# A change to a kernel

A Trainium2 kernel in raw Bass. Each change is traced through the code before it is run; then its result is given, and at the end why.

## The inputs

From the reference program:

~~~python
D_MODEL = 1024
BATCH = 1
SEQ = 512
DEPTH = 2
N_MIXERS = 2
N_POOL_LAYERS = (DEPTH + 1) // 2
N_MLA_LAYERS = DEPTH // 2
POOL_WINDOWS = (2, 4, 8, 16)
N_POOL_GROUPS = len(POOL_WINDOWS)
POOL_GROUP = D_MODEL // N_POOL_GROUPS
N_HEADS = D_MODEL // 128
QK_NOPE_DIM = 128
QK_ROPE_DIM = 64
V_HEAD_DIM = 128
Q_LORA_RANK = 3 * D_MODEL // 8
KV_LORA_RANK = D_MODEL // 8
QK_HEAD_DIM = QK_NOPE_DIM + QK_ROPE_DIM
ROPE_THETA = 10000.0
Q_BLOCK = 128
D_FF = ((8 * D_MODEL // 3 + 255) // 256) * 256
RMS_EPS = 1e-6
DEPTH_2 = 1
N_MIXERS_2 = 4
QBLOCK = 128
NORM_EPS = 1e-6
NEG_BIG = -1e30
F32 = jnp.float32
DA_HEADS = 8
DA_HEAD_DIM = 64
DA_IN_WIDTH = 3 * DA_HEADS * 2 * DA_HEAD_DIM
NSA_HEADS = 16
NSA_KV_GROUPS = 2
NSA_HEAD_DIM = 64
NSA_QBLOCK = 64
CMP_BLOCK = 32
CMP_STRIDE = 16
CMP_HIDDEN = 256
SEL_BLOCK = 64
N_SELECT = 8
WINDOW = 512
NSA_IN_WIDTH = NSA_HEADS * NSA_HEAD_DIM + 6 * NSA_KV_GROUPS * NSA_HEAD_DIM + 3 * NSA_HEADS
GDN_HEADS = 8
GDN_HEAD_DIM = 128
def setup_inputs(seed=0):
    out = dict(first_inputs(seed))
    for name, value in second_inputs(seed + 1).items():
        if name != "x":
            out[name + "_2"] = value
    return out
def setup_inputs(seed=0):
    import zlib
    import numpy as np
    out = dict(_drawn_inputs(seed))
    spreads = {}
    factors = {'mla_q_norm': 8.0,
     'mla_kv_norm': 6.359,
     'norm_ffn_2': 3.616,
     'da_q_norm_2': 3.797,
     'da_k_norm_2': 3.41,
     'da_subln_2': 3.66,
     'moe_b_group_2': 4.746,
     'moe_b_router_2': 7.007}
    for name, (base, spread) in spreads.items():
        noise = np.random.default_rng([zlib.crc32(name.encode()), seed]).standard_normal(out[name].shape)
        drawn = base * np.exp(spread * noise) if base else spread * noise
        out[name] = jnp.asarray(drawn.astype(out[name].dtype))
    for name, factor in factors.items():
        out[name] = (out[name] * factor).astype(out[name].dtype)
    return out
~~~

## The kernel

This version passes the check below. Parts that the changes do not touch are left out, as marked.

~~~python
from contextlib import ExitStack
from dataclasses import dataclass
import numpy as np
import concourse.bass as bass
from concourse import mybir
F32 = mybir.dt.float32
F32R = mybir.dt.float32r
I32 = mybir.dt.int32
U32 = mybir.dt.uint32
ALU = mybir.AluOpType
ACT = mybir.ActivationFunctionType
AX_X = mybir.AxisListType.X
P = 128
S = 512
T = S // P
# ... lines 16 to 18 left out
FC = F // P
# ... lines 20 to 40 left out
ERAW = 8
EUNITS = E * EU
# ... lines 43 to 69 left out
class NormSems:
# ... lines 71 to 78 left out
    lo: object
# ... lines 80 to 88 left out
PLAIN = 1
QUARTERED = FC - 2 * PLAIN
# ... lines 91 to 94 left out
TOKENS = {0: (0, 0), 2: (1, 0), 4: (1, 1)}
TURNED_SUMS = {1: 0, 3: 1, 5: 2, 6: 3}
# ... lines 97 to 118 left out
    earlier = np.arange(G)[None, :] < np.arange(G)[:, None]
# ... lines 120 to 135 left out
def build_program(nc, stream, experts, x, positions, gains, rows, lams, router, consts, band, out, moe_rows):
    ctx = ExitStack()
    with ctx:
# ... lines 139 to 150 left out
        PS = ctx.enter_context(nc.psum_tensor("PS", [P, 8, 512], F32))
# ... lines 152 to 159 left out
        AH = sb("AH", [P, C, S], F32R)
        AL = sb("AL", [P, C, S], F32R)
# ... lines 162 to 186 left out
        def split_hi(act, u, turn=0, at=0):
# ... lines 188 to 190 left out
            act.activation(unit_home(WH, u, at), raw[:, u % SLOTS, :], ACT.Copy).then_inc(unit_hi, 1)
# ... lines 192 to 199 left out
        def keep_busy(pe, bank, n, some=None):
            some = AL[:, 3, :] if some is None else some
            for _ in range(n):
                pe.matmul(PS[:, bank, :], some[:, 0:P], some[:, 0:512], start=True, stop=True)
        def square_tile(act, b, n, t, junk=None):
            act.wait_ge(b.added, n + 1)
            if junk is None:
# ... lines 207 to 218 left out
        def gain_tile(dve, b, n, t, rows_g, row):
            invert_tile(dve, b, n, t)
            if n >= 2:
                dve.wait_ge(b.turned, n - 1)
            dve.scalar_tensor_tensor(rows_g[:, n % 2, :], X[:, t, :], rstd[:, t:t + 1], row[:, :], ALU.mult,
                                     ALU.mult).then_inc(b.gained, 1)
        def turn_tile(pe, b, n, t, rows_g):
            pe.wait_ge(b.gained, n + 1)
            for c in range(C):
                mm = pe.transpose(PS[:, 2 * t + c // 4, (c % 4) * P:(c % 4 + 1) * P], rows_g[:, n % 2, c * P:(c + 1) * P],
                                  ident)
            mm.then_inc(b.turned, 1)
        def tile_banks(t):
            return PS[:, 2 * t:2 * t + 2, :].rearrange("p a (b s) -> p (a b) s", s=P)
        def tile_hi(act, b, n, t):
            act.wait_ge(b.turned, n + 1)
            act.activation(AH[:, :, t * P:(t + 1) * P], tile_banks(t), ACT.Copy).then_inc(b.hi, 1)
        def tile_lo(dve, b, n, t):
            dve.wait_ge(b.hi, n + 1)
            dve.tensor_tensor(AL[:, :, t * P:(t + 1) * P], tile_banks(t), AH[:, :, t * P:(t + 1) * P].bitcast(F32),
                              ALU.subtract).then_inc(b.lo, 1)
        def rejoin_tile(dve, b, rejoined, HF, t):
            cols = slice(t * P, t * P + P)
# ... lines 242 to 247 stand in the diff
        def through_latent_attention(held):
            tile_here = [sem(f"x_tile{t}_here") for t in range(T)]
            gains_here = sem("gains_here")
            consts_here = sem("consts_here")
            tables_here = sem("pool_tables_here")
            row_here = sem("pool_row_here")
            ffn_row_here = sem("ffn_row_here")
            copied = sem("constants_copied")
            warmed = sem("warmed")
            scaled = sem("pool_scaled")
            pooled = sem("pooled")
            p_hi = sem("pooled_hi")
            p_lo = sem("pooled_lo")
            w_scaled = sem("pool_w_scaled")
            w_hi = sem("pool_w_hi")
            mixed = sem("pool_mixed")
            b = norm_sems("n0")
            f = norm_sems("n1")
            v = norm_sems("n2")
            down_made = sem("f0_tile_made")
            mix_row_here = sem("mla_mix_row_here")
            mla_row_here = sem("mla_row_here")
            rope_in = sem("rope_in")
# ... lines 271 to 274 left out
            with nc.Block() as block, ExitStack() as tmp:
# ... lines 276 to 292 left out
                memory = hidden_memory("f0", tmp, 112, 112)
                rejoined = sem("f0rejoined")
# ... lines 295 to 312 left out
                def _(act):
# ... lines 314 to 324 left out
                                       scale=1.0 / D).then_inc(b.rooted, 1)
                    def pooled_hi(t):
                        act.wait_ge(pooled, t + 1)
                        act.activation(AH[:, :, t * P:(t + 1) * P], tile_banks(t), ACT.Copy).then_inc(p_hi, 1)
                    pooled_hi(0)
                    act.wait_ge(gains_here, 16)
                    act.wait_ge(w_scaled, 1)
                    for c in range(C):
                        w = slice(c * 256, (c + 1) * 256)
                        act.activation(unit_home(WH, 0, ASIDE)[:, w], raw[:, 0, w], ACT.Copy,
                                       scale=gain_col("mix0", c)).then_inc(unit_hi if c == C - 1 else w_hi, 1)
                    for t in range(1, T):
                        pooled_hi(t)
                    split_hi(act, 1, at=ASIDE)
                    act.wait_ge(consts_here, 16)
                    square_tile(act, f, 0, 0)
                    root_tile_eps(act, f, 0, 0)
                    square_tile(act, f, 1, 1)
                    root_tile_eps(act, f, 1, 1)
                    tile_hi(act, f, 0, 0)
                    tile_hi(act, f, 1, 1)
                    square_tile(act, f, 2, 2)
                    root_tile_eps(act, f, 2, 2)
                    split_hi(act, 2, at=ASIDE)
# ... lines 349 to 355 stand in the diff
                    dve.memset(warm[:, :].bitcast(F32), 1.0).then_inc(warmed, 1)
                    def scale_tile(t):
                        invert_tile(dve, b, t, t)
                        dve.tensor_scalar(xs[:, t, :], X[:, t, :], rstd[:, t:t + 1], None, ALU.mult).then_inc(scaled, 1)
                    for t in range(T - 1):
                        scale_tile(t)
                    def pooled_lo(t):
                        dve.wait_ge(p_hi, t + 1)
                        dve.tensor_tensor(AL[:, :, t * P:(t + 1) * P], tile_banks(t),
                                          AH[:, :, t * P:(t + 1) * P].bitcast(F32), ALU.subtract).then_inc(p_lo, 1)
                    dve.wait_ge(unit_landed[0], 16)
                    dve.wait_ge(row_here, 16)
                    w4 = raw[:, 0, :].rearrange("p (g k d) -> p g k d", g=4, k=2)
                    dve.tensor_tensor(w4, w4, scale_row[:, :].rearrange("p (g d) -> p g d", g=4).unsqueeze(2)
                                      .broadcast_to([P, 4, 2, 256]), ALU.mult).then_inc(w_scaled, 1)
                    scale_tile(T - 1)
                    pooled_lo(0)
                    for c in range(C):
                        w = slice(c * 256, (c + 1) * 256)
                        if c == C - 1:
                            dve.wait_ge(unit_hi, 1)
                        else:
                            dve.wait_ge(w_hi, c + 1)
                        ins = dve.scalar_tensor_tensor(unit_home(WL, 0, ASIDE)[:, w], raw[:, 0, w], gain_col("mix0", c),
# ... lines 380 to 405 left out
                    rejoin_tile(dve, f, rejoined, memory[5], 0)
                    rejoin_tile(dve, f, rejoined, memory[5], 1)
# ... lines 408 to 415 left out
                def _(pe):
# ... lines 417 to 448 left out
                    pe.wait_ge(f.lo, 1)
# ... lines 450 to 453 left out
                swiglu(block, "f0", U_FFN0, silu, memory, f, rejoined,
# ... lines 455 to 523 left out
        def hidden_memory(tag, where, before_sums, before_hidden):
            with ExitStack() as gone:
                if before_sums:
                    sb(tag + "sums_gap", [P, before_sums], F32, gone)
                TH = sb(tag + "TH", [P, 4, 4, 256], F32R, gone)
                with ExitStack() as soon:
                    TF = sb(tag + "TF", [P, 4, 4, 256], F32, soon)
                TL = sb(tag + "TL", [P, 4, 4, 256], F32R, gone)
# ... lines 532 to 534 left out
            FH = sb(tag + "FH", [P, FC, S], F32R, where)
            with ExitStack() as gone:
                HF = sb(tag + "HF", [P, FC, S], F32, gone)
            FL = sb(tag + "FL", [P, FC, S], F32R, where)
            return TH, TF, TL, part, FH, HF, FL
        def swiglu(block, tag, u0, silu, memory, entered, rejoined, meanwhile, leave):
            TH, TF, TL, part, FH, HF, FL = memory
# ... lines 542 to 546 left out
            plain_made = sem(tag + "plain_made")
# ... lines 548 to 552 left out
            m_made = sem(tag + "m_made")
# ... lines 554 to 559 left out
            rejoin = HF[:, 14:22, :]
# ... lines 561 to 571 left out
            def sum_at(k, s):
                if isinstance(s, int) and s == 0:
                    return HF[:, 6 + k, :].rearrange("p (c n) -> p c n", c=4)
                return plain[:, k // 2, 0:4, 256 + P * (k % 2):256 + P * (k % 2) + P]
            def landed(engine, s, odd):
                if isinstance(s, int):
                    engine.wait_ge(unit_landed[slot_of(odd)], 16 * ((u0 + 2 * PLAIN + s) // SLOTS + 1))
                else:
                    engine.wait_ge(unit_landed[slot_of(odd)],
                                   8 * (s - odd) + 16 * ((u0 + 2 * PLAIN + odd) // SLOTS + 1))
            def weight_sum(engine, k, s, odd):
                a11, a12, a21, a22 = (weights_of(odd, f, h) for f in range(2) for h in range(2))
                x, y, op = ((a21, a22, ALU.add), (sum_at(0, s), a11, ALU.subtract),
                            (a12, sum_at(1, s), ALU.subtract), (a11, a21, ALU.subtract))[k]
                if not (isinstance(s, int) and s == 0):
                    engine.wait_ge(q_lo, 7 * s - 7 + SUM_OF[k] + 1)
                if k == 0 or k == 3:
                    landed(engine, s, odd)
                else:
                    engine.wait_ge(summed, 4 * s + k)
                engine.tensor_tensor(sum_at(k, s), x, y, op).then_inc(summed, 1)
# ... lines 593 to 598 left out
            def output(odd, i, f_half, half):
# ... lines 600 to 602 left out
                if isinstance(i, int):
                    return HF[:, 2 * i + f_half, cols]
                return HF[:, bass.ds(2 * i + f_half, 1), cols].rearrange("p a s -> p (a s)")
# ... lines 606 to 613 left out
            def _(pool):
                pool.sem_inc(h_made, 2 * PLAIN)
            @block.sync
            def _(sp):
                for k in range(2, 2 * PLAIN + 2):
                    load_unit(sp, u0 + k)
                with nc.sync.Fori(1, n - PLAIN + 1) as i:
                    for k in range(2):
                        sp.wait_ge(q_lo, 14 * i + 7 * k - 7)
                        sp.dma_start(raw[:, slot_of(k), :], stream[bass.ds(2 * i + u0 + 2 * PLAIN + k, 1), :, :]
# ... lines 624 to 629 left out
            def _(pe):
# ... lines 631 to 634 left out
                        mm = product(pe, PS[:, to, tokens], WH[:, slot, w], WL[:, slot, w],
                                     AH[:, c, tokens], AL[:, c, tokens], c == 0, c == C - 1)
                    return mm
                for half in range(2):
                    tokens = slice(half * 256, half * 256 + 256)
                    pe.wait_ge(entered.lo, 2 * half + 2)
                    for part, name, made in ((0, "gate", gate_made), (1, "up", up_made)):
                        pe.wait_ge(unit_lo, u0 + part + 1)
                        for k in range(2):
                            mm = pair(part, k, tokens, 2 * part + k)
                            if half:
                                mm.then_inc(unit_used if k else made, 1)
                            elif (name, k) in meanwhile:
                                meanwhile[name, k](pe)
                def shake(bank, n):
                    for _ in range(n):
                        pe.matmul(PS[:, bank, 256:384], AL[:, 3, 0:P], AL[:, 3, 0:P], start=True, stop=True)
                def quarter_product(q, s, odd, to, start, stop):
                    for c in range(4):
                        if q in TURNED_SUMS:
                            hi, lo = TH[:, TURNED_SUMS[q], c, :], TL[:, TURNED_SUMS[q], c, :]
                        else:
                            hi, lo = (tokens_of(x, *TOKENS[q])[:, c, :] for x in (AH, AL))
# ... lines 658 to 663 stand in the diff
                        s = 2 * i - 2 * PLAIN + odd
                        pe.wait_ge(c_made, 4 * s + 4)
                        if odd:
                            pe.wait_ge(plain_made, 2)
                        pe.wait_ge(q_lo, 7 * s + 1)
                        quarter_product(0, s, odd, 0, True, True)
                        pe.wait_ge(t_lo, 1)
                        pe.wait_ge(q_lo, 7 * s + 2)
                        quarter_product(1, s, odd, 2, True, True)
                        pe.wait_ge(q_lo, 7 * s + 3)
                        quarter_product(2, s, odd, 1, True, True)
                        pe.wait_ge(t_lo, 2)
                        pe.wait_ge(q_lo, 7 * s + 4)
                        pe.wait_ge(copied, 4 * s + 1)
                        quarter_product(3, s, odd, 0, False, True)
                        pe.wait_ge(q_lo, 7 * s + 5)
                        pe.wait_ge(copied, 4 * s + 2)
                        quarter_product(4, s, odd, 2, False, True)
                        pe.wait_ge(t_lo, 3)
                        pe.wait_ge(q_lo, 7 * s + 6)
                        quarter_product(5, s, odd, 3, True, True)
                        pe.wait_ge(t_lo, 4)
                        pe.wait_ge(q_lo, 7 * s + 7)
# ... lines 687 to 696 left out
            def _(act):
                def quarter_hi(q, s, odd):
                    if q in SUMMED:
                        act.wait_ge(summed, 4 * s + SUMMED[q] + 1)
                    else:
                        landed(act, s, odd)
                    act.activation(quarter(WH, q), source(q, s, odd), ACT.Copy).then_inc(q_hi, 1)
                def sum_hi(k):
                    act.wait_ge(rejoined, T + k + 1)
                    act.activation(TH[:, k, :, :], t_plain(k), ACT.Copy).then_inc(t_hi, 1)
                def copy_out(k, odd, to):
                    act.activation(part[:, k, :], bank(odd, to), ACT.Copy).then_inc(copied, 1)
                def plain_silu(k):
                    if k:
                        act.wait_ge(unit_used, u0 + 1)
                    else:
                        act.wait_ge(gate_made, 1)
                    act.activation(silu[:, k, :], PS[:, k, :], ACT.Silu).then_inc(silu_made, 1)
                def down_hi(half):
                    u = u0 + 2 * n
                    w = slice(half * D, half * D + D)
                    act.wait_ge(unit_landed[u % SLOTS], 16 * (u // SLOTS + 1))
                    return act.activation(WH[:, u % SLOTS, w], raw[:, u % SLOTS, w], ACT.Copy)
                def silu_half(f_half, s):
                    act.wait_ge(c_made, 4 * s + (12 if f_half else 10))
                    act.activation(silu[:, f_half, :], silu[:, f_half, :], ACT.Silu).then_inc(silu_made, 1)
# ... lines 723 to 737 stand in the diff
                        silu_half(1, s - 1)
                    if following is not None:
                        act.wait_ge(m_made, 7 * s + 3)
                        quarter_hi(2, following, 1 - odd)
                    else:
# ... lines 743 to 750 stand in the diff
                        quarter_hi(4, following, 1 - odd)
                    else:
                        down_hi(1).then_inc(unit_hi, 1 + QUARTERED)
                    act.wait_ge(m_made, 7 * s + 6)
                    act.wait_ge(c_made, 4 * s + 8)
                    copy_out(3, odd, 3)
                    if following is not None:
                        quarter_hi(5, following, 1 - odd)
                    if not odd:
                        silu_half(0, s)
                    act.wait_ge(m_made, 7 * s + 7)
                    if following is not None:
                        quarter_hi(6, following, 1 - odd)
                    else:
                        u = u0 + 2 * n + 1
                        act.wait_ge(unit_landed[u % SLOTS], 16 * (u // SLOTS + 1))
                        act.activation(unit_home(WH, u), raw[:, u % SLOTS, :], ACT.Copy).then_inc(unit_hi, 1)
                act.activation(silu[:, 0, 0:1], ident[:, 0:1], ACT.Silu).then_inc(table_loaded, 1)
                act.wait_ge(table_loaded, 1)
                plain_silu(0)
                sum_hi(0)
                plain_silu(1)
                quarter_hi(0, 0, 0)
                quarter_hi(1, 0, 0)
                sum_hi(1)
                quarter_hi(2, 0, 0)
                quarter_hi(3, 0, 0)
# ... lines 778 to 787 stand in the diff
                unit(last, 1, None)
                h_high(2 * n - 2)
                h_high(2 * n - 1)
                h_high(0)
                h_high(1)
                for d in range(2, n):
                    split_hi(act, u0 + 2 * n + d)
                    if d < n - 1:
                        h_high(2 * DOWN_ORDER[d + 1])
                        h_high(2 * DOWN_ORDER[d + 1] + 1)
                act.activation(spare[:, 2:3], ident[:, 0:1], ACT.Sqrt).then_inc(table_loaded, 1)
            @block.vector
            def _(dve):
                def quarter_lo(q, s, odd):
                    dve.wait_ge(q_hi, 7 * s + q + 1)
                    dve.tensor_tensor(quarter(WL, q), source(q, s, odd), quarter(WH, q).bitcast(F32),
                                      ALU.subtract).then_inc(q_lo, 1)
                def sum_lo(k):
                    dve.wait_ge(t_hi, k + 1)
                    if k < 2:
                        dve.wait_ge(rejoined, T + k + 2)
                    dve.tensor_tensor(TL[:, k, :, :], t_plain(k), TH[:, k, :, :].bitcast(F32),
                                      ALU.subtract).then_inc(t_lo, 1)
                def token_sum(k, x, y):
                    dve.wait_ge(rejoined, T + (0 if k == 3 else k))
                    dve.tensor_tensor(t_plain(k), x, y, ALU.subtract).then_inc(rejoined, 1)
                def plain_h(k):
# ... lines 815 to 819 left out
                    dve.tensor_tensor(HF[:, k, :], silu[:, k, :], PS[:, 2 + k, :], ALU.mult).then_inc(plain_made, 1)
# ... lines 821 to 825 left out
                def h_low(j, count):
                    dve.wait_ge(h_hi, count)
                    dve.tensor_tensor(FL[:, j, :], HF[:, j, :], FH[:, j, :].bitcast(F32), ALU.subtract).then_inc(h_lo, 1)
                def multiply(i, s, f_half):
                    dve.wait_ge(silu_made, 2 * i + f_half + 1)
                    dve.wait_ge(c_made, 4 * s + (12 if f_half else 10))
                    dve.tensor_tensor(hidden(HF, i, f_half), hidden(HF, i, f_half), silu[:, f_half, :],
                                      ALU.mult).then_inc(h_made, 1)
                def unit(s, i, odd, following, after_it):
                    if following is not None:
                        quarter_lo(0, following, 1 - odd)
                        quarter_lo(1, following, 1 - odd)
                        weight_sum(dve, 1, following, 1 - odd)
                    dve.wait_ge(m_made, 7 * s + 3)
                    dve.wait_ge(copied, 4 * s + 1)
                    dve.tensor_tensor(output(odd, i, 0, 0), part[:, 0, :], bank(odd, 1), ALU.add).then_inc(c_made, 1)
                    if following is not None:
                        quarter_lo(2, following, 1 - odd)
                        weight_sum(dve, 2, following, 1 - odd)
                        quarter_lo(3, following, 1 - odd)
                    else:
                        h_low(2 * n - 4, 1)
                        dve.wait_ge(q_hi, 7 * QUARTERED + 1)
                        down_lo(0).then_inc(q_lo, 1)
                        h_low(2 * n - 3, 2)
                    dve.wait_ge(m_made, 7 * s + 5)
                    dve.wait_ge(copied, 4 * s + 3)
                    dve.tensor_tensor(output(odd, i, 0, 1), part[:, 2, :], bank(odd, 2), ALU.add).then_inc(c_made, 1)
                    if following is not None:
                        quarter_lo(4, following, 1 - odd)
                        weight_sum(dve, 3, following, 1 - odd)
                        quarter_lo(5, following, 1 - odd)
                    if odd:
                        multiply(i, s, 0)
                    if after_it is not None:
                        weight_sum(dve, 0, after_it, odd)
                    dve.wait_ge(m_made, 7 * s + 7)
                    dve.tensor_tensor(output(odd, i, 1, 1), part[:, 1, :], bank(odd, 0), ALU.add).then_inc(c_made, 1)
                    dve.wait_ge(copied, 4 * s + 4)
                    dve.tensor_tensor(output(odd, i, 1, 0), bank(odd, 0), part[:, 3, :], ALU.subtract).then_inc(c_made, 1)
                    if following is not None:
                        quarter_lo(6, following, 1 - odd)
                    else:
                        dve.wait_ge(unit_hi, u0 + 2 * n + 1)
# ... lines 870 to 880 stand in the diff
                token_sum(2, t_plain(1), tokens_of(rejoin, 1, 0))
                weight_sum(dve, 1, 0, 0)
                sum_lo(1)
                quarter_lo(2, 0, 0)
                quarter_lo(3, 0, 0)
                weight_sum(dve, 2, 0, 0)
                token_sum(3, tokens_of(rejoin, 1, 1), tokens_of(rejoin, 0, 1))
                sum_lo(2)
                quarter_lo(4, 0, 0)
                weight_sum(dve, 3, 0, 0)
                quarter_lo(5, 0, 0)
                sum_lo(3)
                quarter_lo(6, 0, 0)
                plain_h(0)
# ... lines 895 to 900 stand in the diff
                        unit(s, i, odd, s + 1, s + 2)
                unit(last - 1, n - 1, 0, last, None)
                unit(last, n - 1, 1, None, None)
                split_lo(dve, u0 + 2 * n + 1)
                h_low(2 * n - 2, 3)
                h_low(2 * n - 1, 4)
                h_low(0, 5)
                h_low(1, 6)
                for d in range(2, n):
                    split_lo(dve, u0 + 2 * n + d)
                    if leave.meanwhile and d == 4:
                        leave.meanwhile(dve)
                    if d < n - 1:
                        h_low(2 * DOWN_ORDER[d + 1], 2 * d + 3)
                        h_low(2 * DOWN_ORDER[d + 1] + 1, 2 * d + 4)
        def root_tile_eps(act, b, n, t):
            act.wait_ge(b.summed, n + 1)
            act.activation(rstd[:, 4 + t:5 + t], rstd[:, t:t + 1], ACT.Sqrt, bias=const("eps"),
                           scale=1.0 / D).then_inc(b.rooted, 1)
        def rope_angles(dve, rope_in, angle, pos, posf, ang, turns):
            two_pi = 2.0 * np.pi
            c1 = 6.28125
            c2 = float(np.float32(int((two_pi - c1) * 2 ** 21) / 2 ** 21))
# ... lines 924 to 953 left out
        def mla_down(block, tmp, v, added_made, row_here, row, rows_g, mla_row, mla_row_here, angle, ang, rot, CTH, CTL,
# ... lines 955 to 988 left out
            def _(pe):
                def part(p, n, between=()):
# ... lines 991 to 996 left out
                    pe.wait_ge(v.lo, n + 1)
# ... lines 998 to 1032 left out
            def _(act):
# ... lines 1034 to 1045 left out
                def ct_hi(n):
                    t = ORDER[n]
                    act.wait_ge(turned, n + 1)
                    act.activation(ct(CTH, t), ct_banks(t), ACT.Copy).then_inc(hi, 1)
# ... lines 1050 to 1060 left out
                for part, done in ((slice(0, 1152), half_hi), (slice(1152, UNIT), unit_hi)):
                    act.activation(unit_home(WH, u, ASIDE)[:, part], raw[:, u % SLOTS, part], ACT.Copy).then_inc(done, 1)
# ... lines 1063 to 1081 left out
            def _(dve):
# ... lines 1083 to 1101 left out
                def lo(n):
# ... lines 1103 to 1131 left out
                lo(0)
                scale(3)
                lo(1)
                lo(2)
                split_lo(dve, U_MLA + 4)
                lo(3)
# ... lines 1138 to 1148 left out
        def mla_up(block, tmp, CTH, CTL, ct_lo, last_turn, rot, krot, kr_rotated, QN, QR, KN, KR, V, emptied):
# ... lines 1150 to 1218 left out
            def _(act):
                for n in range(0, last + 1, 2):
                    wait_made(act, n)
                    dst, scale = home(n)
                    act.activation(dst, bank(n), ACT.Copy, scale=scale).then_inc(emptied[0], 1)
# ... lines 1224 to 1252 left out
        def mla_attend(block, QN, KN, QR, KR, V, O, up_emptied):
# ... lines 1254 to 1263 left out
            with ExitStack() as tmp:
# ... lines 1265 to 1320 left out
                def _(act):
                    for i in range(N + 2):
# ... lines 1323 to 1330 left out
                        if 0 <= j < N:
# ... lines 1332 to 1334 left out
                            for m in range(2):
                                act.wait_ge(turned, 2 * j + m + 1)
                                act.activation(turned_probs[:, j % 2, m, 0:w], PS[:, 4 + m, 0:w],
                                               ACT.Copy).then_inc(copied, 1)
# ... lines 1339 to 1367 left out
        def second_swiglu_and_differential_attention(O, held):
# ... lines 1369 to 1381 left out
            with nc.Block() as block, ExitStack() as later:
# ... lines 1383 to 1406 left out
                def _(act):
                    for t in range(T):
                        act.wait_ge(turned, t + 1)
                        act.activation(AH[:, :, t * P:(t + 1) * P], tile_banks(t), ACT.Copy).then_inc(o_hi, 1)
# ... lines 1411 to 1413 left out
                def _(dve):
                    for t in range(T):
                        dve.wait_ge(o_hi, t + 1)
                        dve.tensor_tensor(AL[:, :, t * P:(t + 1) * P], tile_banks(t),
# ... lines 1418 to 1421 left out
                with ExitStack() as tmp:
# ... lines 1423 to 1429 left out
                    memory = hidden_memory("f1", tmp, 0, 0)
                    rejoined = sem("f1rejoined")
# ... lines 1432 to 1440 left out
                        unit_into(pe, 2, 1)
                        pe.wait_ge(unit_lo, u0 + 4)
                        unit_into(pe, 3, 0).then_inc(made, 1)
                        unit_into(pe, 3, 1).then_inc(made, 1)
                        unit_into(pe, 2, 2)
                        turn_tile(pe, f, 0, 0, rows_g)
                        unit_into(pe, 2, 3).then_inc(unit_used, 1)
                        turn_tile(pe, f, 1, 1, rows_g)
                        unit_into(pe, 3, 2).then_inc(made, 1)
                        unit_into(pe, 3, 3).then_inc(unit_used, 1)
                    @block.scalar
                    def _(act):
                        act.activation(spare[:, 3:4], ident[:, 0:1], ACT.Sqrt).then_inc(root_loaded, 1)
                        square_tile(act, f, 0, 0)
                        root_tile_eps(act, f, 0, 0)
                        square_tile(act, f, 1, 1)
                        root_tile_eps(act, f, 1, 1)
                        tile_hi(act, f, 0, 0)
                        split_hi(act, U_FFN1, at=ASIDE)
                        tile_hi(act, f, 1, 1)
                        split_hi(act, U_FFN1 + 1, at=ASIDE)
                        square_tile(act, f, 2, 2)
                        root_tile_eps(act, f, 2, 2)
# ... lines 1464 to 1470 stand in the diff
                            if t < T - 1:
                                dve.wait_ge(made, t + 1)
                            else:
                                dve.wait_ge(unit_used, u0 + 4)
                            dve.tensor_tensor(X[:, t, :], X[:, t, :],
                                              PS[:, 2 * t:2 * t + 2, :].rearrange("p a n -> p (a n)"),
                                              ALU.add).then_inc(f.added, 1)
                        add(0)
                        dve.wait_ge(row_here, 16)
                        gain_tile(dve, f, 0, 0, rows_g, ffn_row)
                        add(1)
                        gain_tile(dve, f, 1, 1, rows_g, ffn_row)
                        tile_lo(dve, f, 0, 0)
                        split_lo(dve, U_FFN1, at=ASIDE)
                        tile_lo(dve, f, 1, 1)
                        add(2)
                        add(3)
                        split_lo(dve, U_FFN1 + 1, at=ASIDE)
                        gain_tile(dve, f, 2, 2, rows_g, ffn_row)
                        gain_tile(dve, f, 3, 3, rows_g, ffn_row)
                        tile_lo(dve, f, 2, 2)
                        rejoin_tile(dve, f, rejoined, memory[5], 0)
                        rejoin_tile(dve, f, rejoined, memory[5], 1)
# ... lines 1494 to 1497 left out
                    swiglu(block, "f1", U_FFN1, silu, memory, f, rejoined,
# ... lines 1499 to 1539 left out
        def da_in(block, held, w, v, down_made, mix_row_here, mix_row, rows_g, QK, V, QT, KT, square, ls, unsloped, lam_ready, emptied, qk_emptied):
# ... lines 1541 to 1586 left out
            def _(pe):
                pe.wait_ge(v.lo, 1)
                pe.wait_ge(unit_lo, U_DA + 1)
                part_into(pe, 0, 0, 0)
                pe.wait_ge(v.lo, 2)
# ... lines 1592 to 1595 left out
                pe.wait_ge(v.lo, 3)
# ... lines 1597 to 1599 left out
                pe.wait_ge(v.lo, 4)
# ... lines 1601 to 1628 left out
            def last_out(act, k):
# ... lines 1630 to 1633 left out
                act.activation(V[:, ORDER[k], 512:1024], PS[:, bank(5, k), :], ACT.Copy).then_inc(emptied, 1)
            @block.scalar
            def _(act):
                def qk_out(n):
                    act.wait_ge(turned, n + 1)
                    dst, scale = home(n)
                    act.activation(dst, PS[:, n % 4, :], ACT.Copy, scale=scale).then_inc(qk_emptied[0], 1)
# ... lines 1641 to 1662 left out
                for b in range(6):
                    if b == 0:
# ... lines 1665 to 1667 left out
                        for half, done in ((slice(0, 1024), half_hi), (slice(1024, 2048), unit_hi)):
                            act.activation(WH[:, u % SLOTS, half], raw[:, u % SLOTS, half], ACT.Copy).then_inc(done, 1)
# ... lines 1670 to 1680 left out
                    for k in range(T if b < 5 else 0):
# ... lines 1682 to 1687 left out
                        if b < 4:
# ... lines 1689 to 1691 left out
                            act.activation(QK[:, t, b * 512:(b + 1) * 512], PS[:, bank(b, k), :],
                                           ACT.Copy).then_inc(emptied, 1)
                        else:
                            act.activation(V[:, t, 0:512], PS[:, bank(b, k), :], ACT.Copy).then_inc(emptied, 1)
# ... lines 1696 to 1789 left out
        def da_attend(block, QT, KT, V, O, buffer, total, stat, ls, held, lam_ready, v_here, qk_here, maxed, heads_out,
# ... lines 1791 to 1869 left out
            def _(act):
# ... lines 1871 to 1874 left out
                def head_out(h):
                    act.wait_ge(weighed, T * (h + 1))
                    act.activation(head_cols(h), PS[:, 6 + h % 2, :].rearrange("p (q d) -> p q d", q=T), ACT.Copy
                                   ).then_inc(heads_out, 1)
                for i in range(N + 6):
# ... lines 1880 to 1891 left out
                    if 0 <= j < N:
# ... lines 1893 to 1896 left out
                        act.activation(turned_probs[:, j % 2, 0:w], PS[:, 4 + j % 2, 0:w], ACT.Copy).then_inc(copied, 1)
# ... lines 1898 to 1990 left out
        def da_out(block, O, normal, normal_part, late_squared):
# ... lines 1992 to 2017 left out
            def _(act):
                for half in range(2):
                    act.wait_ge(heads_turned, half + 1)
                    act.activation(first_half(AH, half), first_bank(half), ACT.Copy,
                                   scale=gain_col("da_sub")).then_inc(heads_hi, 1)
                for t in range(1, T):
                    act.wait_ge(heads_turned, t + 2)
                    act.activation(AH[:, :, t * P:(t + 1) * P], tile_banks(t), ACT.Copy,
# ... lines 2026 to 2031 left out
            def _(dve):
                def lo_tile(t):
                    dve.wait_ge(heads_hi, t + 2)
                    dve.scalar_tensor_tensor(AL[:, :, t * P:(t + 1) * P], tile_banks(t), gain_col("da_sub"),
# ... lines 2036 to 2106 left out
        def route(block, m, qk_used, weighed, made, heads_lo, turn_heads):
# ... lines 2108 to 2270 left out
            def _(act):
                act.activation(m.before_r[:, :], const("before"), ACT.Copy).then_inc(tables, 1)
# ... lines 2273 to 2284 left out
                for t in range(last):
# ... lines 2286 to 2289 left out
                    act.activation(m.XT[:, t, :, :], tile_banks(t), ACT.Copy).then_inc(copied, 1)
                square_half(0)
                act.wait_ge(x_turned, 2 * last + 1)
                act.activation(m.XT[:, last, 0:4, :], PS[:, 2 * last, :].rearrange("p (c s) -> p c s", s=P),
                               ACT.Copy).then_inc(copied, 1)
# ... lines 2295 to 2299 left out
                act.activation(m.rows_g[:, last % 2, :], m.rows_g[:, last % 2, :], ACT.Copy,
# ... lines 2301 to 2468 left out
        def run_experts(block, m, counted, index_ready, shares_tabled, rows_stored, x_stored, act_rounds):
# ... lines 2470 to 2497 left out
            def _(sp):
# ... lines 2499 to 2501 left out
                with nc.sync.Fori(0, final) as i:
                    following = (i + 1) % (EUNITS // ERAW)
                    for j in range(ERAW):
                        sp.wait_ge(unit_lo, ERAW * i + j + 1)
                        sp.dma_start(eraw[:, j, :],
                                     experts[bass.ds(following, 1), j, :, :].rearrange("a p n -> p (a n)")
                                     ).then_inc(landed[j], 16)
            @block.tensor
            def _(pe):
                rounds = rounds_of(pe)
                with nc.Fori(0, rounds, engines=(mybir.EngineType.PE,), hint_back_edge=True) as r:
                    def unit(k):
                        pe.wait_ge(unit_lo, EUNITS * r + k + 1)
                        return WEH[:, k % ESLOTS, :], WEL[:, k % ESLOTS, :]
# ... lines 2516 to 2522 left out
                    def half_up(n, acc, k0, part):
                        wh, wl = unit(k0 + part)
# ... lines 2525 to 2540 left out
                    def down(n, part):
                        wh, wl = unit(down_unit(n) + part)
# ... lines 2543 to 2573 left out
            def _(act):
                act.activation(spare[:, 5:6], ident[:, 0:1], ACT.Silu).then_inc(table_loaded, 1)
                act.wait_ge(table_loaded, 1)
                with nc.scalar.Fori(0, act_rounds) as r:
                    def hi(k):
                        act.wait_ge(landed[k % ERAW], (EUNITS // ERAW * 16) * r + 16 * (k // ERAW + 1))
                        act.wait_ge(unit_used, EUNITS * r + k + 1)
                        act.activation(WEH[:, k % ESLOTS, :], eraw[:, k % ERAW, :], ACT.Copy).then_inc(unit_hi, 1)
                    def rows_out(n):
                        act.wait_ge(rows_turned, E * r + n + 3)
                        act.activation(GH[:, n % 2, :, :].rearrange("p (a b) s -> p a (b s)", a=2), PS[:, 3:5, :],
                                       ACT.Copy).then_inc(g_hi, 1)
# ... lines 2586 to 2589 left out
                    def h_out(n):
                        act.wait_ge(h_turned, E * r + n + 2)
                        act.activation(HH[:, :, :], PS[:, 2, :].rearrange("p (k s) -> p k s", s=P),
                                       ACT.Copy).then_inc(h_hi, 1)
                    def y_out(n):
                        act.wait_ge(unit_used, EUNITS * r + down_unit(n) + 2 + ESLOTS)
                        act.wait_ge(y_free, E * r + n + 1)
                        act.activation(y[:, n % 2, :], PS[:, 5:7, :].rearrange("p a n -> p (a n)"), ACT.Copy,
# ... lines 2598 to 2630 left out
            def _(dve):
                rounds = rounds_of(dve)
                with nc.vector.Fori(0, rounds) as r:
                    def lo(k):
# ... lines 2635 to 2650 left out
                    lo(0)
                    rows_out(0)
                    lo(1)
# ... lines 2654 to 2657 left out
                    lo(2)
                    lo(3)
                    rows_out(1)
                    for n in range(E):
                        after = up_unit(n) + 2
                        if n + 1 < E:
                            lo(after)
                            lo(after + 1)
                            gate_up(n)
                            lo(after + 2)
                            h_out(n)
                            lo(after + 3)
                            lo(after + 4)
                            lo(after + 5)
                            if n + 2 < E:
                                rows_out(n + 2)
                        else:
                            lo(after)
                            gate_up(n)
                            h_out(n)
                            lo(after + 1)
# ... lines 2679 to 2684 left out
            def _(pool):
# ... lines 2686 to 2695 left out
                with nc.gpsimd.Fori(0, rounds) as r:
# ... lines 2697 to 2727 left out
def lay_out(a):
# ... lines 2729 to 2741 left out
    for k, (lo, hi) in enumerate(MLA_PARTS):
        units[U_MLA + k, :, 0:(hi - lo) * 576] = w[:, lo:hi, :].reshape(P, (hi - lo) * 576)
# ... lines 2744 to 2795 left out
~~~

## The check

Each version is built for the chip and then run in the instruction-level simulator with its race detector on. The run must end, and the outputs must be finite and agree with the reference within bounds. A version can fail by a data race, a semaphore race, a deadlock, NaN or inf, wrong values, a read of memory that it has not written, or a refusal by the build. The simulator fills memory that was never written with NaN and refuses most reads of bytes that still belong to an earlier tile.

## Change 1, to the kernel above

~~~diff
--- before.py
+++ after.py
@@ -242,6 +242,9 @@
             dve.wait_ge(b.lo, t + 1)
             dve.tensor_tensor(HF[:, 14:22, cols], AH[:, :, cols].bitcast(F32), AL[:, :, cols].bitcast(F32),
                               ALU.add).then_inc(rejoined, 1)
+        def rejoin_turned(act, b, rejoined, HF, t):
+            act.wait_ge(b.lo, t + 1)
+            act.activation(HF[:, 14:22, t * P:t * P + P], tile_banks(t), ACT.Copy).then_inc(rejoined, 1)
         def norm_sems(tag):
             return NormSems(*[sem(tag + name) for name in ("added", "summed", "meaned", "rooted", "inverted", "gained",
                                                            "turned", "hi", "lo")])
@@ -349,7 +352,9 @@
                     square_tile(act, f, 3, 3)
                     root_tile_eps(act, f, 3, 3)
                     tile_hi(act, f, 2, 2)
+                    rejoin_turned(act, f, rejoined, memory[5], 2)
                     tile_hi(act, f, 3, 3)
+                    rejoin_turned(act, f, rejoined, memory[5], 3)
                 @block.vector
                 def _(dve):
                     dve.memset(spare[:, 1:2], EPS).then_inc(warmed, 1)
@@ -658,6 +663,7 @@
                         mm = product(pe, bank(odd, to), quarter(WH, q)[:, c, :], quarter(WL, q)[:, c, :], hi, lo,
                                      start and c == 0, stop and c == 3, not start)
                     mm.then_inc(m_made, 1)
+                pe.wait_ge(rejoined, T)
                 shake(7, 3)
                 with nc.Fori(PLAIN, n, engines=(mybir.EngineType.PE,), hint_back_edge=True) as i:
                     for odd in range(2):
@@ -723,15 +729,26 @@
                 def h_high(j):
                     act.wait_ge(h_made, j + 1)
                     act.activation(FH[:, j, :], HF[:, j, :], ACT.Copy).then_inc(h_hi, 1)
-                def unit(s, odd, following):
+                def first_copy(s, odd):
                     act.wait_ge(m_made, 7 * s + 1)
                     act.wait_ge(c_made, 4 * s + 5)
                     copy_out(0, odd, 0)
-                    if following is not None:
-                        quarter_hi(0, following, 1 - odd)
+                def second_copy(s, odd):
                     act.wait_ge(m_made, 7 * s + 2)
                     act.wait_ge(c_made, 4 * s + 7)
                     copy_out(1, odd, 2)
+                def third_copy(s, odd):
+                    act.wait_ge(m_made, 7 * s + 4)
+                    copy_out(2, odd, 0)
+                def unit(s, odd, following, copied_ahead=False):
+                    if not copied_ahead:
+                        first_copy(s, odd)
+                    if following is not None:
+                        quarter_hi(0, following, 1 - odd)
+                    if copied_ahead:
+                        third_copy(s, odd)
+                    else:
+                        second_copy(s, odd)
                     if following is not None:
                         quarter_hi(1, following, 1 - odd)
                     if odd:
@@ -743,8 +760,8 @@
                         h_high(2 * n - 4)
                         down_hi(0).then_inc(q_hi, 1)
                         h_high(2 * n - 3)
-                    act.wait_ge(m_made, 7 * s + 4)
-                    copy_out(2, odd, 0)
+                    if not copied_ahead:
+                        third_copy(s, odd)
                     if following is not None:
                         quarter_hi(3, following, 1 - odd)
                         act.wait_ge(m_made, 7 * s + 5)
@@ -778,10 +795,14 @@
                 sum_hi(2)
                 act.wait_ge(unit_used, u0 + 2)
                 quarter_hi(4, 0, 0)
+                first_copy(0, 0)
+                sum_hi(3)
+                second_copy(0, 0)
                 quarter_hi(5, 0, 0)
-                sum_hi(3)
                 quarter_hi(6, 0, 0)
-                with nc.scalar.Fori(PLAIN, n - 1) as i:
+                unit(0, 0, 1, copied_ahead=True)
+                unit(1, 1, 2)
+                with nc.scalar.Fori(PLAIN + 1, n - 1) as i:
                     unit(2 * i - 2 * PLAIN, 0, 2 * i - 2 * PLAIN + 1)
                     unit(2 * i - 2 * PLAIN + 1, 1, 2 * i - 2 * PLAIN + 2)
                 unit(last - 1, 0, last)
@@ -870,11 +891,9 @@
                         down_lo(1).then_inc(unit_lo, 1 + QUARTERED)
                     if odd:
                         multiply(i, s, 1)
-                rejoin_tile(dve, entered, rejoined, HF, 2)
-                rejoin_tile(dve, entered, rejoined, HF, 3)
+                weight_sum(dve, 0, 0, 0)
                 token_sum(0, tokens_of(rejoin, 0, 1), tokens_of(rejoin, 0, 0))
                 token_sum(1, tokens_of(rejoin, 1, 1), t_plain(0))
-                weight_sum(dve, 0, 0, 0)
                 sum_lo(0)
                 quarter_lo(0, 0, 0)
                 quarter_lo(1, 0, 0)
@@ -895,6 +914,7 @@
                 plain_h(1)
                 dve.wait_ge(m_made, 1)
                 weight_sum(dve, 0, 1, 1)
+                dve.wait_ge(plain_made, 2)
                 with nc.vector.Fori(PLAIN, n - 1) as i:
                     for odd in range(2):
                         s = 2 * i - 2 * PLAIN + odd
@@ -1464,7 +1484,9 @@
                         square_tile(act, f, 3, 3)
                         root_tile_eps(act, f, 3, 3)
                         tile_hi(act, f, 2, 2)
+                        rejoin_turned(act, f, rejoined, memory[5], 2)
                         tile_hi(act, f, 3, 3)
+                        rejoin_turned(act, f, rejoined, memory[5], 3)
                     @block.vector
                     def _(dve):
                         def add(t):
~~~

### Trace

1. The hunks in order.
 - Helper `rejoin_turned`: ACT copies `tile_banks(t)` (PSUM banks 2t, 2t+1) into `HF[:, 14:22, t*P:t*P+P]`, waits `b.lo`, increments `rejoined`.
 - f0 ACT: the helper runs for tiles 2 and 3, each after its `tile_hi`.
 - PE: `pe.wait_ge(rejoined, T)` before `shake(7, 3)`.
 - ACT `unit`: split into `first_copy`, `second_copy`, `third_copy`, with a `copied_ahead` form that takes the third copy before `quarter_hi(1)`.
 - ACT start: two copies of unit 0 come before `quarter_hi(5)`, around `sum_hi(3)`. Units 0 and 1 are peeled and the loop starts at `PLAIN + 1`.
 - DVE: two `rejoin_tile` calls removed, `weight_sum(dve, 0, 0, 0)` moved up, and a `plain_made` wait added.
 - f1 ACT: the same two helper calls.

2. Operands of the helper. The source has shape [P, 8, 128], fp32 in PSUM, the same as in `tile_hi`. The destination is 8 rows by 128 columns of fp32 SBUF. ACT may read PSUM and write SBUF. `memory[5]` in the tuple `TH, TF, TL, part, FH, HF, FL` is HF. Legal.

3. Does ACT's extra read of banks 4 to 7 collide with DVE? For t=2 it waits `b.lo` >= 3, so `tile_lo(2)` has completed on banks 4, 5. DVE's next PSUM read is `tile_lo(3)` on banks 6, 7. For t=3 it waits `b.lo` >= 4. ACT and DVE are never on one bank together.

4. Can the new waits block? ACT: `tile_hi(2)`, wait lo 3, `tile_hi(3)`, wait lo 4. In f1, DVE does `gain_tile` 2 and 3, then `tile_lo(2)`, which needs hi 3. Gain 3 needs rooted 4, issued by ACT before `tile_hi(2)`, and turned 2, which is from earlier tiles. `tile_lo(3)` needs hi 4, and that needs only lo 3. No cycle.

5. Can PE overwrite banks 4 to 7 while ACT reads them? The half products go to `2 * part + k` = 0..3. `shake` writes bank 7, and the new wait for `rejoined` >= 4 precedes it and the quarter products. The `meanwhile` calls run in half 0 and their bodies are left out. Turning tile 3 writes banks 6, 7, which ACT rereads only after `lo` 4. The shown code is covered.

6. `rejoined` now has two incrementers: DVE gives 2 (tiles 0, 1) and ACT gives 2. Can a wait be met by the wrong ones? The lowest waits are `T` = 4, in PE, `token_sum(0)` and `token_sum(3)`. The fifth increment comes from `token_sum(0)` itself, behind its wait for 4. So 4 means exactly all four tiles. `sum_hi(0)` waits 5, `token_sum(1)` waits 5, `sum_lo(0)` waits 6, and these later counts are DVE's alone. No race.

7. Values: HF formerly held AH + AL, and now holds the transposed fp32 row itself, which those two split. The difference is within rounding.

8. Do the writes to HF start too early for another buffer there? Tiles 0 and 1 already wrote the first halves of rows 14 to 21 after `tile_lo(2)`. Tiles 2 and 3 take the second halves at about that time. The allocations around are left out, so the exact neighbours cannot be listed. The printed lines show no reader of those bytes before `token_sum`.

9. Moved `weight_sum(0,0,0)`: it writes `HF[:, 6, :]`, waits only for `landed`, and makes `summed` 1. The removed rejoins waited `b.lo` 3 and 4, increments of DVE itself, so no foreign ordering went with them. `weight_sum(1)` waits `summed` 1. Token sums read rows 14 to 21 and t_plain. Nothing reads row 6 before its write.

10. ACT start, unit 0. `first_copy(0,0)` needs m_made 1 and c_made 5. m_made 1 needs c_made 4, q_lo 1 and rejoined 4. DVE gives q_lo 1 after `sum_lo(0)` (t_hi 1) and q_hi 1, both issued before. `second_copy` needs m_made 2, so t_lo 1 and q_lo 2, also available. Neither needs `sum_hi(3)`, `quarter_hi(5)` or `quarter_hi(6)`.

11. What about c_made 5 and 7 before any add of unit 0? The waits fit a base of 8: `multiply` waits 4s+10 after the second add of unit s, so base + 4s + 2 = 4s + 10. The lines that set this base are left out. Would a base raised in `plain_h` cause a deadlock? It would, since `plain_h` follows `sum_lo(3)`, which needs the delayed `sum_hi(3)`. But the printed end of `plain_h` raises only `plain_made`, and PE's staged waits for t_lo 1 to 4 have a purpose only if c_made 4 holds before `sum_lo(3)`. This points to an early base, yet remains unseen.

12. Banks and part in the early copies. PE's product 3 rewrites `bank(0,0)` only after copied 1, and product 4 rewrites `bank(0,2)` after copied 2. The order of `copied` is still copy 0, 1, 2, 3, so DVE's waits for 4s+1, 4s+3 and 4s+4 keep their meaning. `part` rows 0 and 1 have no earlier unit's reader. Closed.

13. `unit(0, 0, 1, copied_ahead=True)`: does `quarter_hi` overwrite a weight still in use? `quarter_hi(0,1,1)` follows the m_made 1 wait. `third_copy` waits m_made 4, then quarter 1 (needs 2), quarter 2 (waits 3) and quarter 3 (needs 4) are safe. Quarter 4 waits 5 as before.

14. Is m_made 4 reachable before `quarter_hi(1,1,1)`? Product 3 of unit 0 needs t_lo 2, q_lo 4 and copied 1, all from instructions already queued by ACT and DVE. DVE's `weight_sum(0,1,1)` needs m_made 1. DVE's `quarter_lo(1,1,1)` then waits q_hi 9, which waits m_made 4 only. No cycle.

15. Peeled ints. `landed` with s=2, odd=0 gives 16*((u0+4)//SLOTS+1). The register form gives 16 + 16*((u0+2)//SLOTS+1). These agree for two slots, which the factor 8 per unit implies. `sum_at` picks HF rows only for s == 0; s=1 and 2 pick `plain`, the same as DVE's register form. Trips: D_FF = 2816, FC = 22, n = 11. The old loop i=1..9 covered units 0 to 17. Now units 0, 1 are peeled and i=2..9 covers 2 to 17, the last with following 18. Then come 18 and 19. Nothing is lost or doubled.

16. `dve.wait_ge(plain_made, 2)` waits on DVE's own two earlier increments. Both `plain_h` need silu_made 1 and 2, issued by ACT before the copies. This also fixes that the silu rows have been read before DVE's adds of unit 0 overwrite them. It cannot hang.

17. Weighing: bank sharing, counts, weight reuse and trip counts all close on printed lines. The riskiest new access is ACT's late read of banks 4 to 7, closed against PE by `pe.wait_ge(rejoined, T)`. The remaining doubt is the unseen base of c_made, where a late one would deadlock, and unseen `meanwhile` bodies. The forecast is a pass.

Verdict before the run: it passes the check (chance of passing: 82 in 100).

### Result

The version passed the check. It also gave the right result on a Trainium2 chip.

## Why change 1 passed

A near version failed with a data race:

~~~text
PsumBankConflict: PSUM bank conflict (core 0): DVE READ(PS) and the earlier Activation READ(PS) both use PSUM bank 4, partitions 0-31, and nothing orders them: the earlier instruction is Activation instruction #37 and engine DVE is only synchronized with Activation instructions through #36.
Prior Instruction I-142 : ACT Activation out=[dt.float32@f0HF_set+7424:[[11264, 128], [512, 8], [1, 128]]] in=[dt.float32@PS_set+2048:[[4096, 128], [1, 1024]], 0, 1, 0] func=ActivationFunctionType.Copy  update:S[f0rejoined]++1
[cut]
~~~

From that version to this one:

~~~diff
--- before.py
+++ after.py
@@ -243,5 +243,6 @@
             dve.tensor_tensor(HF[:, 14:22, cols], AH[:, :, cols].bitcast(F32), AL[:, :, cols].bitcast(F32),
                               ALU.add).then_inc(rejoined, 1)
-        def rejoin_turned(act, rejoined, HF, t):
+        def rejoin_turned(act, b, rejoined, HF, t):
+            act.wait_ge(b.lo, t + 1)
             act.activation(HF[:, 14:22, t * P:t * P + P], tile_banks(t), ACT.Copy).then_inc(rejoined, 1)
         def norm_sems(tag):
@@ -352,7 +353,7 @@
                     root_tile_eps(act, f, 3, 3)
                     tile_hi(act, f, 2, 2)
-                    rejoin_turned(act, rejoined, memory[5], 2)
+                    rejoin_turned(act, f, rejoined, memory[5], 2)
                     tile_hi(act, f, 3, 3)
-                    rejoin_turned(act, rejoined, memory[5], 3)
+                    rejoin_turned(act, f, rejoined, memory[5], 3)
                 @block.vector
                 def _(dve):
@@ -891,7 +892,7 @@
                     if odd:
                         multiply(i, s, 1)
+                weight_sum(dve, 0, 0, 0)
                 token_sum(0, tokens_of(rejoin, 0, 1), tokens_of(rejoin, 0, 0))
                 token_sum(1, tokens_of(rejoin, 1, 1), t_plain(0))
-                weight_sum(dve, 0, 0, 0)
                 sum_lo(0)
                 quarter_lo(0, 0, 0)
@@ -910,8 +911,9 @@
                 sum_lo(3)
                 quarter_lo(6, 0, 0)
+                plain_h(0)
+                plain_h(1)
                 dve.wait_ge(m_made, 1)
                 weight_sum(dve, 0, 1, 1)
-                plain_h(0)
-                plain_h(1)
+                dve.wait_ge(plain_made, 2)
                 with nc.vector.Fori(PLAIN, n - 1) as i:
                     for odd in range(2):
@@ -1483,7 +1485,7 @@
                         root_tile_eps(act, f, 3, 3)
                         tile_hi(act, f, 2, 2)
-                        rejoin_turned(act, rejoined, memory[5], 2)
+                        rejoin_turned(act, f, rejoined, memory[5], 2)
                         tile_hi(act, f, 3, 3)
-                        rejoin_turned(act, rejoined, memory[5], 3)
+                        rejoin_turned(act, f, rejoined, memory[5], 3)
                     @block.vector
                     def _(dve):
~~~

The place most easily broken is the second ACT read of the banks of tiles 2 and 3. `tile_hi` and then `rejoin_turned` both read `tile_banks(t)`, while DVE's `tile_lo(t)` reads the same banks and waits only `b.hi`, which `tile_hi` raises. The near version's message names this: DVE READ(PS) on bank 4 against Activation #37, the copy that updates `f0rejoined`, with DVE synchronized only through #36. Bank 4 belongs to tile 2; `tile_lo(2)` is the likely DVE partner, since the message prints no DVE instruction.

The line `act.wait_ge(b.lo, t + 1)` puts ACT's second read after `tile_lo(t)` has completed. The deciding rule comes from the message and from the PSUM page of the Trainium skill: two engines on one bank and quadrant collide, reads against reads included.

The other risks close too. `pe.wait_ge(rejoined, T)` holds PE's `shake` and quarter products off banks 4 to 7 until ACT has read them. `token_sum` needs `rejoined` at 4, which only all four tiles give. The early copies keep the order of `copied`. The diff between the versions also moves `weight_sum(dve, 0, 0, 0)` and the `plain_h` calls and adds a `plain_made` wait; the message shows no fault in those.

The trace in hindsight. The forecast was right. Step 3 decided it: `b.lo` >= 3 puts ACT's reread of banks 4, 5 after `tile_lo(2)`, and `tile_lo(3)` uses banks 6, 7.

Step 8 claims more than the printed code shows: "Tiles 0 and 1 already wrote the first halves of rows 14 to 21 after `tile_lo(2)`". That order is printed for f1, but in f0 the lines before those `rejoin_tile` calls are left out.

Step 4 is false where it says that hi 4 "needs only lo 3": `tile_hi(3)` also waits for `b.turned` at 4, which PE raises in lines that are left out. Step 14 is false where it says that q_hi 9 waits "m_made 4 only": `quarter_hi` also waits for `summed` or for the landed unit.

Step 11 rested on the left-out base of `c_made`, and steps 5 and 8 on `meanwhile` bodies and allocations not printed; step 15 inferred two slots. The pass settles that no deadlock arises from `c_made`, and that the checker finds no conflict in those unseen parts. The chip run gave the right result as well.

To carry over. When a second engine read of a PSUM bank is added after the one that signals another engine, check that a wait orders it against that engine's read too, since two reads of one bank and quadrant also collide.
